# A change to a kernel

A Trainium2 kernel in raw Bass. Each change is traced through the code before it is run; then its result is given, and at the end why.

## The inputs

From the reference program:

~~~python
D_MODEL = 1024
BATCH = 1
SEQ = 256
DEPTH = 2
N_A = DEPTH // 2
N_B = DEPTH - N_A
CONV_WIDTH = 31
N_HEADS = 8
HEAD_DIM = 64
V_DIM = 2 * HEAD_DIM
QK_WIDTH = 2 * N_HEADS * HEAD_DIM
V_WIDTH = N_HEADS * V_DIM
N_BUCKETS = 32
MAX_DISTANCE = 128
Q_BLOCK = 128
N_EXPERTS = 16
N_GROUPS = 4
EXPERTS_PER_GROUP = N_EXPERTS // N_GROUPS
TOP_K = 2
D_EXPERT = 512
ALPHA = (2.0 * DEPTH) ** 0.25
BETA = (8.0 * DEPTH) ** -0.25
LN_EPS = 1e-5
DEPTH_2 = 1
ATTN_HEADS = 8
ATTN_KV_GROUPS = 2
IDX_HEADS = 4
IDX_DIM = 64
TOPK_MAX = 256
NUM_BUCKETS = 32
HGRN_HEADS = 4
HGRN_DIM = 128
HGRN_CHUNK = 64
CONV_W = 512
CONV_K = 3
D_FF = 4 * D_MODEL
ATTN_W = ATTN_HEADS * HEAD_DIM
KV_W = ATTN_KV_GROUPS * HEAD_DIM
HGRN_W = HGRN_HEADS * HGRN_DIM
N_BRANCH = 3
EPS = 1e-6
SPLITS = (ATTN_W, KV_W, KV_W,
          IDX_HEADS * IDX_DIM, IDX_DIM, IDX_HEADS,
          HGRN_W, HGRN_W, HGRN_W, HGRN_W,
          CONV_W, CONV_W, CONV_W,
          N_BRANCH * D_MODEL)
def setup_inputs(seed=0):
    out = dict(first_inputs(seed))
    for name, value in second_inputs(seed + 1).items():
        if name != "x":
            out[name + "_2"] = value
    return out
def setup_inputs(seed=0):
    import zlib
    import numpy as np
    out = dict(_drawn_inputs(seed))
    spreads = {}
    factors = {'b_subln_g': 2.743,
     'q_norm_g_2': 8.0,
     'k_norm_g_2': 8.0,
     'hgrn_norm_g_2': 8.0,
     'ln_mlp_g_2': 3.355}
    for name, (base, spread) in spreads.items():
        noise = np.random.default_rng([zlib.crc32(name.encode()), seed]).standard_normal(out[name].shape)
        drawn = base * np.exp(spread * noise) if base else spread * noise
        out[name] = __import__('jax').numpy.asarray(drawn.astype(out[name].dtype))
    for name, factor in factors.items():
        out[name] = (out[name] * factor).astype(out[name].dtype)
    return out
~~~

## The kernel

This version passes the check below. Parts that the changes do not touch are left out, as marked.

~~~python
from contextlib import ExitStack
import math
import concourse.bass as bass
from concourse import mybir
F32 = mybir.dt.float32
I32 = mybir.dt.int32
ALU = mybir.AluOpType
ACT = mybir.ActivationFunctionType
AX = mybir.AxisListType.X
P = 128
D = 1024
T = 256
NT = T // P
KD = D // P
HALF = 512
RING = 4
# ... lines 17 to 22 stand in the diff
EXPERTS = 16
GROUPS = 4
PER_GROUP = EXPERTS // GROUPS
SLOTS = P
STEPS = GROUPS + 1
STEP_BLOCKS = 3 * PER_GROUP
ALPHA = (2.0 * LAYERS) ** 0.25
LN_EPS = 1e-5
RMS_EPS = 1e-6
# ... lines 32 to 36 left out
HH = 4
# ... lines 38 to 40 left out
BIAS_LINE = 512
# ... lines 42 to 44 left out
R_CLG, R_CLB, R_BDW, R_MIXG, R_MIXB, R_FFNG, R_FFNB, R_MIX2, R_MLP2, R_CW2 = (
    0, 8, 16, 24, 40, 56, 72, 88, 96, 104)
R_ROWS = 116
def program(nc, a, out):
    ctx = ExitStack()
    with ctx:
# ... lines 51 to 53 left out
        def sem(name):
            if name not in sems:
                sems[name] = ctx.enter_context(nc.semaphore(name))
            return sems[name]
        ring = sb("ring", [P, RING, BLK])
        xtok = sb("xtok", [P, NT, D])
        xT = sb("xT", [P, KD, T])
        res = sb("res", [P, NT, D])
        rows = [sb(f"rows{i}", [P, 2, D]) for i in range(2)]
        ident = sb("ident", [P, P])
        ones = sb("ones", [P, P])
        mean_w = sb("mean_w", [P, P])
# ... lines 66 to 70 left out
        params = sb("params", [P, P])
        pcol = sb("pcol", [P, R_ROWS])
        wdw = sb("wdw", [P, CONV * KD])
# ... lines 74 to 83 left out
        tables = sb("tables", [33, 2 * HEADS])
# ... lines 85 to 92 left out
            def take(*shape):
                n = math.prod(shape)
                view = arena[:, at[0]:at[0] + n]
                at[0] += n
                assert at[0] <= ARENA, at[0]
                names = "abc"[:len(shape)]
                if len(shape) > 1:
                    view = view.rearrange(f"p ({' '.join(names)}) -> p {' '.join(names)}",
                                          **dict(zip(names, shape)))
                return view
            take.at = at
            return take
        take = carve(0)
# ... lines 106 to 111 stand in the diff
        squares = take(KD, T)
        cstd = take(2, T)
        wst = take(2, P)
        onehot = take(BIAS_LINE)
        line = take(BIAS_LINE)
        shifted = take(2, HEADS * T)
        reverse = take(P)
        take = carve(0)
# ... lines 120 to 126 left out
        y_sb = take(STEPS, D)
        take = carve(0)
        kT = take(KD, T)
        qT = take(KD, T)
        vtok = take(NT, D)
        bias1 = take(HEADS, T)
# ... lines 133 to 136 left out
        otok = take(NT, D)
        osq = take(D)
        take = carve(0)
        akv = take(NT, HALF)
        qaT = take(4, T)
        bias2 = take(HEADS, T)
        mb0 = take(HEADS, P)
# ... lines 144 to 185 left out
        take = carve(0)
# ... lines 187 to 235 left out
        lines = nc.dram_tensor("bias_lines", (2 * HEADS, BIAS_LINE), F32, kind="Internal")
        biases = nc.dram_tensor("biases", (P, 2, HEADS * T), F32, kind="Internal")
# ... lines 238 to 241 left out
        def use(label, b):
            uses[label] = (b, count[b], 0)
            count[b] += 1
# ... lines 245 to 257 left out
        def bank(label):
            return banks[uses[label][0]]
        def claim(pe, label, i=0):
            if uses[label][1] or uses[label][2]:
                pe.wait_ge(bank_free[uses[label][0]], nth(label, i))
        def ready(eng, label, i=0):
            eng.wait_ge(bank_ready[uses[label][0]], nth(label, i) + 1)
        def freed(eng, label, i=0):
            eng.wait_ge(bank_free[uses[label][0]], nth(label, i) + 1)
        def full(ins, label):
            ins.then_inc(bank_ready[uses[label][0]], 1)
        def free(ins, label):
            ins.then_inc(bank_free[uses[label][0]], 1)
        def use_transposes(name):
            for b in range(4):
                use((name, b), 4 + b)
        def use_moe(l):
            use(("router", l), 4)
            use(("rank", l), 5)
            for c in range(KD):
                use(("gather", l, c), c % 4)
            for b in range(2):
                use(("gather_over", l, b), b)
            for b in range(3):
                use(("slotsT", l, b), 4 + b)
            use(("slot_gates", l), 7)
            loop = []
            for e in range(PER_GROUP):
                loop += [(("gate", l, e), e % 2 * 2), (("up", l, e), e % 2 * 2 + 1), (("hT", l, e), 4 + e % 2)]
            loop += [(("y", l, 0), 6), (("y", l, 1), 7)]
            use_loop(loop, STEPS)
            for t in range(NT):
                for h in range(2):
                    use(("scatter", l, t, h), 2 * t + h)
        lin = [0]
        def use_lin(label):
# ... lines 294 to 313 stand in the diff
        use_transposes("ln0")
        use_moe(0)
        use_transposes("ln1")
        for n in range(KD):
            use_lin(("k", n))
        for n in range(KD):
            use_lin(("q", n))
        for half in range(2):
            for t in range(NT):
                use_lin(("v", half, t))
        units = [(qt, h) for qt in range(NT) for h in range(HEADS)]
        for u, (qt, h) in enumerate(units):
            use_lin(("s", u))
            use(("pT", u), 4 + u % 2)
            if h % 4 == 0:
                use(("o", qt, h // 4), 6 + h // 4)
        use_transposes("o")
        for half in range(2):
# ... lines 332 to 339 left out
        for b in range(2):
            use(("qaT", b), 4 + b)
        use("kaT", 6)
        use("iqT", 7)
        use("ikT", 4)
# ... lines 345 to 349 left out
        for qt in range(NT):
            for b in range(2):
                use(("is", qt, b), 5 + b)
# ... lines 353 to 355 left out
        for qt in range(NT):
            for u in range(4):
                use_lin(("s2", qt, u))
                for j in range(2):
                    use(("p2T", qt, u, j), 4 + j)
            use(("o2", qt), 6 + qt)
        for b in range(2):
            use(("yaT", b), 4 + b)
# ... lines 364 to 394 left out
        def add(label, src, cols, read, per=0):
# ... lines 396 to 403 left out
        for half in range(2):
            for k, kind in enumerate(("a", "g")):
                add(("pw1", kind, half), wide(w1, k * D + half * HALF, HALF), HALF, ("pw1", kind, half, NT - 1))
        for half in range(2):
            add(("pw2", half), wide(a["a_w_pw2"][0], half * HALF, HALF), HALF, ("pw2", half, NT - 1))
        MOE_ORDER = [("gate", 0), ("up", 0)]
# ... lines 410 to 424 left out
        for half in range(2):
            add(("k", half), wide(wkv, half * HALF, HALF), HALF, ("k", 4 * half + 3))
        for half in range(2):
            add(("q", half), wide(wq, half * HALF, HALF), HALF, ("q", 4 * half + 3))
        for half in range(2):
            add(("v", half), wide(wkv, D + half * HALF, HALF), HALF, ("v", half, NT - 1))
        for half in range(2):
# ... lines 432 to 440 left out
        for name, c0 in (("cc", C_CC), ("ch", C_CH), ("cb", C_CB)):
# ... lines 442 to 449 left out
        MLP_ORDER = [("mu", 0), ("mu", 1), ("md", 0), ("md", 1)]
        assert len(MLP_ORDER) == RING
        for kind, j in MLP_ORDER:
# ... lines 453 to 458 left out
        def landed(pe, label, i=0):
            b = blocks[label]
            pe.wait_ge(slot_landed[b["slot"]], 16 * (b["turn"] + 1) + 16 * b["per"] * i)
        def was_read(eng, label, i=0):
# ... lines 463 to 472 left out
        def skipped(eng, sems_, labels):
            for label in labels:
                last = (ready if sems_ is bank_ready else freed)
# ... lines 476 to 481 left out
        def _(sp):
# ... lines 483 to 499 left out
            for l in range(LAYERS):
                n0 = blocks[("gate", l, 0)]["n"]
                for j in range(STEP_BLOCKS):
                    kind, e = MOE_ORDER[j]
                    loop_end[n0 + (STEPS - 1) * STEP_BLOCKS + j] = ((kind, l, e), STEPS - 1)
            def load_expert(l, j, group):
                kind, e = MOE_ORDER[j]
                w = a[f"moe_w_{kind}"][l].rearrange("e (k p) n -> p e k n", p=P)
                load((kind, l, e), w[:, bass.ds(group * PER_GROUP + e, 1), :, :].rearrange("p e k n -> p (e k) n"))
            def experts(l):
# ... lines 510 to 513 left out
                def rest(i, group, following):
                    for j in range(RING, STEP_BLOCKS):
                        kind, e = MOE_ORDER[j - RING]
# ... lines 517 to 520 left out
                    for j in range(RING):
                        kind, e = MOE_ORDER[j + STEP_BLOCKS - RING]
# ... lines 523 to 530 left out
                with sp.If(more > 0):
                    for j in range(RING):
                        kind, e = MOE_ORDER[j + STEP_BLOCKS - RING]
# ... lines 534 to 536 left out
                with sp.Else():
                    for kind, e in MOE_ORDER[-RING:]:
                        landed(sp, (kind, l, e), GROUPS - 1)
                        sp.sem_inc(slot_landed[blocks[(kind, l, e)]["slot"]], 16 * STEP_BLOCKS // RING)
# ... lines 541 to 549 left out
            def load_mlp(m, i):
                kind, j = MLP_ORDER[m]
                if kind == "mu":
                    src = wmu[:, :, bass.ds(i * 2 + j, 1), :].rearrange("p k j n -> p k (j n)")
                else:
                    src = wmd[:, bass.ds(i * 2 + j, 1), :, :].rearrange("p j k n -> p (j k) n")
# ... lines 556 to 568 left out
        def _(pool):
            g = nc.gpsimd
            g.memset(ident[:], 0.0).then_inc(sem("c0"), 1)
            g.memset(ones[:], 1.0).then_inc(sem("c0"), 1)
            g.memset(mean_w[:], 1.0 / D).then_inc(sem("consts"), 1)
            g.memset(eps_ln[:], LN_EPS).then_inc(sem("consts"), 1)
            g.memset(one1, 1.0).then_inc(sem("consts"), 1)
            g.memset(eps_rms[:], RMS_EPS).then_inc(sem("consts"), 1)
            pool.wait_ge(sem("c0"), 2)
            g.affine_select(out=ident[:], in_=ident[:], compare_op=ALU.not_equal, fill=1.0, base=0,
                            pattern=[[-1, P]], channel_multiplier=1).then_inc(sem("ident"), 1)
# ... lines 580 to 583 left out
            g.memset(hpad[:, :, 0:CONV - 1], 0.0).then_inc(sem("hpad0"), 1)
            g.affine_select(out=earlier[:], in_=ones[:], compare_op=ALU.is_gt, fill=0.0, base=0,
                            pattern=[[1, P]], channel_multiplier=-1).then_inc(sem("consts"), 1)
            g.affine_select(out=lower_e[:], in_=ones[:, 0:16].rearrange("p (a b) -> p a b", a=4),
                            compare_op=ALU.is_gt, fill=0.0, base=0,
                            pattern=[[1, 4], [-1, 4]], channel_multiplier=0).then_inc(sem("consts"), 1)
            g.iota(iota[:], pattern=[[1, STEPS * SLOTS]], base=0, channel_multiplier=0,
                   allow_small_or_imprecise_dtypes=True).then_inc(sem("consts"), 1)
            g.iota(index_g[:], pattern=[[1, GROUPS]], base=0, channel_multiplier=0,
                   allow_small_or_imprecise_dtypes=True).then_inc(sem("consts"), 1)
            g.iota(first_g[:], pattern=[[-1, GROUPS]], base=GROUPS, channel_multiplier=0,
                   allow_small_or_imprecise_dtypes=True).then_inc(sem("consts"), 1)
            for n, b in enumerate(LEVELS):
                m = blockmask[:, n, :].rearrange("p (c b) -> p c b", b=b)
                src = ones[:].rearrange("p (c b) -> p c b", b=b)
                g.affine_select(out=m, in_=src, compare_op=ALU.is_ge, fill=0.0, base=0,
# ... lines 600 to 606 left out
            def tok(n):
# ... lines 608 to 610 left out
                gr = r[:, 0:1, :].broadcast_to([P, NT, D])
                br = r[:, 1:2, :].broadcast_to([P, NT, D])
# ... lines 613 to 618 left out
            def load_rows(n):
                l = n // 2
                gsrc, bsrc = (a["ln_mix_g"], a["ln_mix_b"]) if n % 2 == 0 else (a["ln_ffn_g"], a["ln_ffn_b"])
                for k, src in enumerate((gsrc, bsrc)):
                    pool.dma_start(rows[n % 2][:, k, :], src[l:l + 1, :].broadcast_to([P, D]))\
                        .then_inc(sem(f"rows{n}"), 16)
            def experts(l):
                def copy(i):
                    g.tensor_copy(xg[:], xg_all[:, :, bass.ds(i * SLOTS, SLOTS)]).then_inc(sem(f"xg{l}"), 1)
# ... lines 628 to 631 left out
                copy(0)
                def next_copy(i):
                    ready(pool, ("up", l, PER_GROUP - 1), i - 1)
                    copy(i)
                more = spilled(pool, l)
                with pool.Fori(1, GROUPS) as i:
                    next_copy(i)
                with pool.If(more > 0):
                    next_copy(GROUPS)
# ... lines 641 to 646 stand in the diff
            for table in range(2):
                pool.dma_start(shifted[:, table, :].rearrange("p (h k) -> p h k", h=HEADS),
                               bass.AP(lines, table * HEADS * BIAS_LINE, [[1, P], [BIAS_LINE, HEADS], [1, T]]))\
                    .then_inc(sem("shifted"), 16)
            tok(0)
            experts(0)
            tok(1)
            pool.wait_ge(sem("biases"), 16)
# ... lines 655 to 657 left out
            pool.dma_start(bias1.rearrange("p h k -> p (h k)"), biases.ap()[:, 0, :]).then_inc(sem("bias1"), 16)
# ... lines 659 to 664 left out
            pool.dma_start(bias2.rearrange("p h k -> p (h k)"), biases.ap()[:, 1, :]).then_inc(sem("bias2"), 16)
# ... lines 666 to 676 left out
            for qt in range(NT):
# ... lines 678 to 683 left out
                am = iscore[:, qt:qt + 1, 0:n].broadcast_to([P, HEADS, n])
                g.tensor_tensor(mb[qt], bias2[:, :, P - qt * P:T], am, ALU.add).then_inc(sem("mb"), 1)
        @blk.scalar
        def _(act):
            s = nc.scalar
            def par(dst, src, name):
                act.dma_start(dst, src).then_inc(sem(name), 16)
            def chunks(v):
                return v.rearrange("l (c p) -> (l c) p", p=P)
            for r0, src in ((R_CLG, a["a_ln_g"]), (R_CLB, a["a_ln_b"]), (R_BDW, a["a_b_dw"]),
                            (R_MIXG, a["ln_mix_g"]), (R_MIXB, a["ln_mix_b"]), (R_FFNG, a["ln_ffn_g"]),
                            (R_FFNB, a["ln_ffn_b"]), (R_MIX2, a["ln_mix_g_2"]), (R_MLP2, a["ln_mlp_g_2"]),
                            (R_CW2, a["conv_w_2"][0])):
                src = chunks(src)
                par(params[r0:r0 + src.shape[0], :], src, "par_rows")
# ... lines 699 to 705 stand in the diff
            par(tables[0:32, 0:HEADS], a["rel_bias"], "par_tables")
            par(tables[0:32, HEADS:], a["rel_bias_2"], "par_tables")
            par(onehot[0:33, :], a["bucket_onehot"], "par_tables")
            par(lamb[:].rearrange("p a b -> p (a b)"),
                a["b_lambda"].rearrange("o a b -> o (a b)").broadcast_to([P, 4 * HD]), "par_gains")
            par(subg[:], a["b_subln_g"].broadcast_to([P, VD]), "par_gains")
            par(qg[:], a["q_norm_g_2"].broadcast_to([P, HD]), "par_gains")
            par(kg[:], a["k_norm_g_2"].broadcast_to([P, HD]), "par_gains")
            par(hng[:], a["hgrn_norm_g_2"].broadcast_to([P, VD]), "par_gains")
            def copy(dst, src):
                return s.activation(dst, src, ACT.Copy)
            def evac_T(name, dst, gain=None, shift=None):
                for b in (0, 2):
                    ready(act, (name, b))
                    for c in (2 * b, 2 * b + 1):
                        src = bank((name, b))[:, c % 2 * T:c % 2 * T + T]
                        if gain is None:
                            last = copy(dst[:, c, :], src)
                        elif shift is None:
                            last = s.activation(dst[:, c, :], src, ACT.Copy, scale=pcol[:, gain + c:gain + c + 1])
                        else:
                            last = s.activation(dst[:, c, :], src, ACT.Identity,
                                                scale=pcol[:, gain + c:gain + c + 1],
                                                bias=pcol[:, shift + c:shift + c + 1])
                    free(last, (name, b))
            def std(n, eps):
                for t in range(NT):
# ... lines 733 to 764 stand in the diff
            free(s.activation(cstd[:, 0, :], bank("conv_var")[:, 0:T], ACT.Sqrt, bias=eps_ln[:]), "conv_var")
            act.wait_ge(sem("conv_normal"), 1)
# ... lines 767 to 772 stand in the diff
                for c in range(0, KD, 2):
                    ready(act, ("gather", l, c))
                    free(copy(xg_all[:, c, 0:HALF], bank(("gather", l, c))[:]), ("gather", l, c))
                ready(act, ("gather_over", l, 0))
                free(copy(xg_all[:, 0:4, HALF:], bank(("gather_over", l, 0))[:].rearrange("p (c n) -> p c n", c=4)),
                     ("gather_over", l, 0))
                ready(act, ("slotsT", l, 0))
                free(copy(slots_T[:, 0:2, :], bank(("slotsT", l, 0))[:].rearrange("p (c n) -> p c n", c=2)),
                     ("slotsT", l, 0))
                def step(i):
                    for e in range(PER_GROUP):
# ... lines 784 to 786 left out
                        free(copy(hxT[:, e % 2, :, :], bank(("hT", l, e))[:].rearrange("p (j n) -> p j n", j=4)),
                             ("hT", l, e))
                    ready(act, ("y", l, 0), i)
                    free(copy(y_sb[:, bass.ds(i, 1), 0:HALF].rearrange("p o n -> p (o n)"), bank(("y", l, 0))[:]),
                         ("y", l, 0))
                more = spilled(act, l)
                with act.Fori(0, GROUPS) as i:
# ... lines 794 to 799 left out
            evac_T("ln0", xT, R_MIXG, R_MIXB)
            act.wait_ge(sem("biases"), 16)
            experts(0)
            std("ln1", eps_ln)
            evac_T("ln1", xT, R_FFNG, R_FFNB)
            for name, dst in (("k", kT), ("q", qT)):
                for n in range(0, KD, 2):
                    ready(act, (name, n))
                    free(copy(dst[:, n, :], bank((name, n))[:, 0:T]), (name, n))
            for half in range(2):
                ready(act, ("v", half, 0))
                free(copy(vtok[:, 0, half * HALF:(half + 1) * HALF], bank(("v", half, 0))[:]), ("v", half, 0))
            act.wait_ge(sem("lam_dot"), 1)
            s.activation(lam[:, 2:4], lam[:, 0:2], ACT.Exp).then_inc(sem("lam_exp"), 1)
            def weights(u):
# ... lines 815 to 817 left out
                for m in range(2):
                    s.activation(prob[:, u % 2, m, 0:n], logit[:, u % 2, m, 0:n], ACT.Exp,
                                 bias=dneg[:, u % 2, m:m + 1], accum_out=dsum[:, u % 2, m:m + 1])\
                     .then_inc(sem("dexp"), 1)
            def weights_T(u):
                qt, h = units[u]
                ready(act, ("pT", u))
                free(copy(diffT[:, u % 2, 0:qt + 1, :],
# ... lines 826 to 855 left out
            s.activation(qkstd, qkms, ACT.Sqrt, scale=1.0 / HD, bias=eps_rms[:]).then_inc(sem("qk_std"), 1)
# ... lines 857 to 873 left out
            s.activation(ez, ez, ACT.Exp, scale=-1.0).then_inc(sem("hz"), 1)
            act.wait_ge(sem("hz"), 2)
            s.activation(ez, ez, ACT.Ln, bias=one1[:]).then_inc(sem("hz"), 1)
            s.activation(kk, zf, ACT.Sigmoid, scale=-1.0).then_inc(sem("hk"), 1)
# ... lines 878 to 890 left out
            def weights2(qt, u):
# ... lines 892 to 894 left out
                for j in range(2):
                    s.activation(s2[:, u % 2, j, 0:n], s2[:, u % 2, j, 0:n], ACT.Exp,
                                 bias=aneg[:, u % 2, j:j + 1],
# ... lines 898 to 911 left out
            free(copy(yaT[:, 0:2, :], bank(("yaT", 0))[:].rearrange("p (c t) -> p c t", c=2)), ("yaT", 0))
# ... lines 913 to 916 left out
            free(copy(att01, bank("lev01")[:].rearrange("p (h t) -> p h t", h=HH)), "lev01")
# ... lines 918 to 920 left out
            for t in range(NT):
                act.wait_ge(sem("hms"), t + 1)
                s.activation(hstd[:, t, :], hms[:, t, :], ACT.Sqrt, scale=1.0 / VD, bias=eps_rms[:])\
                 .then_inc(sem("hstd"), 1)
            freed(act, ("yaT", 1))
            for j in range(6):
                for t in range(NT):
                    ready(act, ("gates", j, t))
                    free(s.activation(gates[:, j, t, :], bank(("gates", j, t))[:], ACT.Sigmoid), ("gates", j, t))
            ready(act, ("yhT", 0))
            free(copy(yhT[:, 0:2, :], bank(("yhT", 0))[:].rearrange("p (c t) -> p c t", c=2)), ("yhT", 0))
            evac_T("mixed", xT)
            mean_square("rm1", "mixed_in", (1, 2))
            evac_T("rm1", xT, R_MLP2)
            with act.Fori(0, 4) as i:
                for j in range(2):
# ... lines 937 to 940 left out
                    free(copy(mhT[:, j, :, 0:P], bank(("mT", j, 0))[:].rearrange("p (c n) -> p c n", c=4)),
                         ("mT", j, 0))
        CONSTS = 9
        NORMS = {"ln0": 0, "ln1": 1, "ln2": 2, "ln3": 3}
        @blk.tensor
        def _(pe):
            mm, tr = nc.tensor.matmul, nc.tensor.transpose
            def transposes(name, src):
                for b in range(4):
                    claim(pe, (name, b))
                    for c in (2 * b, 2 * b + 1):
                        for t in range(NT):
                            at = c % 2 * T + t * P
                            last = tr(bank((name, b))[:, at:at + P], src[:, t, c * P:(c + 1) * P], ident[:])
                    full(last, (name, b))
# ... lines 956 to 969 stand in the diff
                    claim(pe, (name, n0 + n))
                    landed(pe, label)
                    for k in range(KD):
                        last = mm(bank((name, n0 + n))[:, 0:T], block(label)[:, k, n * P:(n + 1) * P], xT[:, k, :],
                                  start=k == 0, stop=k == KD - 1)
                    full(last, (name, n0 + n))
# ... lines 976 to 981 stand in the diff
            pe.wait_ge(sem("par_taps"), 16 * 2)
            claim(pe, "taps")
            for n in range(2):
                last = tr(bank("taps")[:, n * 124:(n + 1) * 124], wst[0:124, n, :], ident[0:124, 0:124])
            full(last, "taps")
            pe.wait_ge(sem("consts"), CONSTS)
            pe.wait_ge(sem("table_ahead"), 1)
# ... lines 989 to 1011 stand in the diff
                for q in range(4):
# ... lines 1013 to 1026 stand in the diff
            def norm_T(name):
                pe.wait_ge(sem(f"{name}_xhat"), NT)
                transposes(name, res)
                have_T(name)
            def experts(l):
                n = f"ln{2 * l}"
                claim(pe, ("router", l))
                pe.wait_ge(sem("par_router"), 32)
                for t in range(NT):
                    for k in range(KD):
                        last = mm(bank(("router", l))[:, t * EXPERTS:(t + 1) * EXPERTS], xT[:, k, t * P:(t + 1) * P],
                                  rw[:, k, :], start=k == 0, stop=k == KD - 1)
                full(last, ("router", l))
                claim(pe, ("rank", l))
                pe.wait_ge(sem(f"in_group{l}"), 1)
                r = bank(("rank", l))
                mm(r[:, 0:4], earlier[:], in_group[:, 0, :], start=True, stop=True)
                mm(r[:, 4:8], ones[:], in_group[:, 0, :], start=True, stop=False)
                mm(r[:, 4:8], earlier[:], in_group[:, 1, :], start=False, stop=True)
                mm(r[:, 8:12], ones[:], in_group[:, 0, :], start=True, stop=False)
                full(mm(r[:, 8:12], ones[:], in_group[:, 1, :], start=False, stop=True), ("rank", l))
                pe.wait_ge(sem(f"slots{l}"), NT)
                pe.wait_ge(sem(f"{n}_tok"), 2)
                for c in range(KD):
                    claim(pe, ("gather", l, c))
                    for t in range(NT):
                        last = mm(bank(("gather", l, c))[:], xtok[:, t, c * P:(c + 1) * P], sel_slots[:, t, 0:HALF],
                                  start=t == 0, stop=t == NT - 1)
                    full(last, ("gather", l, c))
                for b in range(2):
                    claim(pe, ("gather_over", l, b))
                    for c in range(4):
                        for t in range(NT):
                            last = mm(bank(("gather_over", l, b))[:, c * P:(c + 1) * P],
                                      xtok[:, t, (4 * b + c) * P:(4 * b + c + 1) * P], sel_slots[:, t, HALF:],
                                      start=t == 0, stop=t == NT - 1)
                    full(last, ("gather_over", l, b))
                for b in range(3):
                    claim(pe, ("slotsT", l, b))
                    for st in range(2 * b, min(2 * b + 2, STEPS)):
                        for t in range(NT):
                            last = tr(bank(("slotsT", l, b))[:, st % 2 * T + t * P:st % 2 * T + (t + 1) * P],
                                      sel_slots[:, t, st * P:(st + 1) * P], ident[:])
                    full(last, ("slotsT", l, b))
                claim(pe, ("slot_gates", l))
                pe.wait_ge(sem(f"gates4_{l}"), 1)
                for st in range(STEPS):
                    for t in range(NT):
                        last = mm(bank(("slot_gates", l))[:, st * PER_GROUP:(st + 1) * PER_GROUP],
                                  sel_slots[:, t, st * P:(st + 1) * P], gates4[:, t, :], start=t == 0, stop=t == NT - 1)
                full(last, ("slot_gates", l))
                def step(i):
                    def into(kind, e):
# ... lines 1080 to 1306 left out
            def mlp(i, first=False, last_=False):
                for j in range(2):
                    for t in range(NT):
                        claim(pe, ("mu", j, t), i)
                        landed(pe, ("mu", j), i)
                        for k in range(KD):
                            last = mm(bank(("mu", j, t))[:], xT[:, k, t * P:(t + 1) * P], block(("mu", j))[:, k, :],
                                      start=k == 0, stop=k == KD - 1)
                        full(last, ("mu", j, t))
                for j in range(2):
                    for t in range(NT):
                        claim(pe, ("mT", j, t), i)
                        pe.wait_ge(sem("mh"), 4 * i + 2 * j + t + 1)
                        for c in range(4):
                            last = tr(bank(("mT", j, t))[:, c * P:(c + 1) * P], mh[:, j, t, c * P:(c + 1) * P], ident[:])
                        full(last, ("mT", j, t))
                    landed(pe, ("md", j), i)
                    for t in range(NT):
                        freed(pe, ("mT", j, t), i)
                        for h in range(2):
                            if first and j == 0:
                                claim(pe, ("md", t, h))
                            for k in range(4):
                                last = mm(bank(("md", t, h))[:], mhT[:, j, k, t * P:(t + 1) * P],
                                          block(("md", j))[:, k, h * HALF:(h + 1) * HALF],
                                          start=first and j == 0 and k == 0, stop=last_ and j == 1 and k == 3)
                    last.then_inc(sem("md_read"), 1)
            mlp(0, first=True)
            with pe.Fori(1, 3) as i:
# ... lines 1336 to 1338 left out
        def _(dve):
            v = nc.vector
            chain = [0]
            def link(ins):
                chain[0] += 1
                ins.then_inc(sem("dve_chain"), 1)
                dve.wait_ge(sem("dve_chain"), chain[0])
            def evac_T(name, dst, gain=None, shift=None):
                for b in (1, 3):
                    ready(dve, (name, b))
                    for c in (2 * b, 2 * b + 1):
                        src = bank((name, b))[:, c % 2 * T:c % 2 * T + T]
                        if gain is None:
                            last = v.tensor_copy(dst[:, c, :], src)
                        elif shift is None:
                            last = v.tensor_scalar(dst[:, c, :], src, pcol[:, gain + c:gain + c + 1], None, ALU.mult)
                        else:
                            last = v.tensor_scalar(dst[:, c, :], src, pcol[:, gain + c:gain + c + 1],
                                                   pcol[:, shift + c:shift + c + 1], ALU.mult, ALU.add)
                    free(last, (name, b))
            def bcast(x, *shape):
# ... lines 1360 to 1407 stand in the diff
                for t in range(NT):
                    ready(dve, ("pw2", half, t))
                    r = res[:, t, half * HALF:(half + 1) * HALF]
                    free(v.tensor_tensor(r, r, bank(("pw2", half, t))[:], ALU.add), ("pw2", half, t))
            def layer_norm(n):
                for t in range(NT):
                    for h in range(2):
                        ins = v.bn_stats(stats[:, t, h, :], res[:, t, h * HALF:(h + 1) * HALF])
                    link(ins)
# ... lines 1417 to 1428 left out
            def experts(l):
                freed(dve, ("router", l))
                if l == 0:
                    dve.wait_ge(sem("par_router"), 32)
                    dve.wait_ge(sem("consts"), CONSTS)
# ... lines 1434 to 1519 left out
                for t in range(NT):
                    for h in range(2):
                        ready(dve, ("scatter", l, t, h))
                        cols = slice(h * HALF, (h + 1) * HALF)
                        ins = v.scalar_tensor_tensor(res[:, t, cols], xtok[:, t, cols], ALPHA,
# ... lines 1525 to 1531 left out
            dve.wait_ge(sem("biases"), 16)
# ... lines 1533 to 1598 left out
            for half in range(2):
                for t in range(NT):
                    cols = slice(half * HALF, (half + 1) * HALF)
# ... lines 1602 to 1622 left out
            for t in range(NT):
# ... lines 1624 to 1628 left out
                ins = v.tensor_reduce(qkms[:, t, 8:10], asq[:, 0:P].rearrange("p (h d) -> p h d", h=2), AX, ALU.add)
                if t == 0:
                    link(ins)
            ins.then_inc(sem("qk_ms"), 1)
            dve.wait_ge(sem("qk_std"), 1)
            link(v.reciprocal(qkms, qkstd))
            for t in range(NT):
# ... lines 1636 to 1640 left out
                for twice in range(2):
                    ins = v.tensor_tensor(kd[:, t, :, twice * HD:(twice + 1) * HD], o, bcast(kg[:].unsqueeze(1), 2, HD),
                                          ALU.mult)
            ins.then_inc(sem("qk_norm"), 1)
# ... lines 1645 to 1658 left out
            for qt in range(NT):
# ... lines 1660 to 1664 left out
                for hh in range(1, IDX_HEADS):
                    ins = v.scalar_tensor_tensor(acc, relus[:, hh, 0:n], iws[:, qt, hh:hh + 1], acc, ALU.mult, ALU.add)
                    if hh < IDX_HEADS - 1:
                        link(ins)
                ins.then_inc(sem("isc"), 1)
# ... lines 1670 to 1686 left out
            for c in range(4):
                tap = [pcol[:, R_CW2 + j * 4 + c:R_CW2 + j * 4 + c + 1] for j in range(3)]
# ... lines 1689 to 1730 left out
            def masked_in(n):
                for t in range(NT):
# ... lines 1733 to 1735 left out
                    src = bank(("lev", n, t))[:].rearrange("p (h t) -> p h t", h=HH)
                    free(v.tensor_tensor(attT[:, t] if n == 0 else masked, src, m, ALU.mult), ("lev", n, t))
                    freed(dve, ("lev", n, t))
                    if n:
                        ins = v.tensor_tensor(attT[:, t], attT[:, t], masked, ALU.add)
                        if n == len(LEVELS):
                            ins.then_inc(sem("att"), 1)
# ... lines 1743 to 1745 left out
            def decayed(n, b):
# ... lines 1747 to 1751 left out
                if b > CHUNK:
                    ins = v.tensor_copy(e_[:, :, half:], g_[:, :, half:])
                else:
                    ins = v.tensor_tensor(e_[:, :, half:], g_[:, :, half:], mid, ALU.subtract)
                ins.then_inc(sem("hdiff"), 1)
# ... lines 1757 to 1789 left out
            for br in range(3):
                for t in range(NT):
                    for h in range(2):
# ... lines 1793 to 1798 left out
                        if br:
                            freed(dve, ("branch", br, t, h))
                            ins = v.tensor_tensor(m, m, g_, ALU.add)
                            if (br, t, h) == (2, NT - 1, 1):
                                ins.then_inc(sem("mixed"), 1)
# ... lines 1804 to 1827 left out
            for t in range(NT):
                for h in range(2):
                    cols = slice(h * HALF, (h + 1) * HALF)
                    ins = v.tensor_tensor(res[:, t, cols], xtok[:, t, cols], bank(("md", t, h))[:], ALU.add)
                ins.then_inc(sem("result"), 1)
# ... lines 1833 to 1862 left out
~~~

## The check

Each version is built for the chip and then run in the instruction-level simulator with its race detector on. The run must end, and the outputs must be finite and agree with the reference within bounds. A version can fail by a data race, a semaphore race, a deadlock, NaN or inf, wrong values, a read of memory that it has not written, or a refusal by the build. The simulator fills memory that was never written with NaN and refuses most reads of bytes that still belong to an earlier tile.

## Change 1, to the kernel above

~~~diff
--- before.py
+++ after.py
@@ -17,6 +17,8 @@
 BLK = 4096
 LAYERS = 2
 CONV = 31
+DVE_CHUNKS = ((0, 1, 2, 3), (4, 5))
+PE_CHUNKS = (6, 7)
 HEADS = 8
 HD = 64
 VD = 128
@@ -106,6 +108,7 @@
         glu = take(NT, D)
         gate_in = take(2, HALF)
         b1row = take(2 * D)
+        diag = take(len(PE_CHUNKS), P)
         b2row = take(D)
         hpad = take(KD, CONV - 1 + T)
         conv = take(KD, T)
@@ -294,20 +297,23 @@
             use(label, lin[0] % 4)
             lin[0] += 1
         use_transposes("x")
-        use("params", 6)
-        use("taps", 7)
-        use("line", 5)
         for half in range(2):
             for kind in ("a", "g"):
                 for t in range(NT):
                     use_lin(("pw1", kind, half, t))
+            if half == 0:
+                use("params", 6)
+                use("taps", 7)
+                use("line", 5)
             for b in range(2):
                 use(("glu", half, b), 4 + b)
+        for n, c in enumerate(PE_CHUNKS):
+            use(("tap", c), 4 + n)
+        use("conv_mean", 6)
+        use("conv_var", 7)
         for table in range(2):
             for q in range(4):
                 use(("bias", table, q), 4 + q)
-        use("conv_mean", 6)
-        use("conv_var", 7)
         for half in range(2):
             for t in range(NT):
                 use_lin(("pw2", half, t))
@@ -641,6 +647,12 @@
                 with pool.Else():
                     pool.wait_ge(sem(f"xg{l}"), GROUPS)
                     pool.sem_inc(sem(f"xg{l}"), 1)
+            for half in range(2):
+                for t in range(NT):
+                    freed(pool, ("pw1", "a", half, t))
+                    freed(pool, ("pw1", "g", half, t))
+                    x = glu[:, t, half * HALF:(half + 1) * HALF]
+                    g.tensor_tensor(x, x, gate_in[:, t, :], ALU.mult).then_inc(sem("glu"), 1)
             load_rows(0)
             load_rows(1)
             pool.wait_ge(sem("lines"), 16)
@@ -699,7 +711,7 @@
             taps = a["a_w_dw"][0].rearrange("j (c p) -> (j c) p", p=P)
             for n in range(2):
                 par(wst[0:124, n, :], taps[n * 124:(n + 1) * 124, :], "par_taps")
-            par(b1row, a["a_b_pw1"].broadcast_to([P, 2 * D]), "par_b1")
+            par(b1row[0:1, :], a["a_b_pw1"], "par_b1")
             par(b2row, a["a_b_pw2"].broadcast_to([P, D]), "par_b2")
             par(rw[:], a["router_w"].rearrange("(k p) e -> p k e", p=P), "par_router")
             par(rbias[:], a["router_bias"].rearrange("(o e) -> o e", o=1).broadcast_to([P, EXPERTS]), "par_router")
@@ -733,32 +745,48 @@
                     act.wait_ge(sem(f"{n}_var"), t + 1)
                     s.activation(rstd[:, t, 0:1], mv[:, t, 1:2], ACT.Sqrt, bias=eps[:]).then_inc(sem(f"{n}_std"), 1)
             evac_T("x", xT)
-            ready(act, "params")
-            free(copy(pcol[:], bank("params")[:, 0:R_ROWS]), "params")
-            ready(act, "taps")
-            free(copy(wdw[:], bank("taps")[:, 0:CONV * KD]), "taps")
-            ready(act, "line")
-            free(copy(line[0:2 * HEADS, :], bank("line")[0:2 * HEADS, :]), "line")
-            freed(act, "line")
-            act.dma_start(lines.ap(), line[0:2 * HEADS, :]).then_inc(sem("lines"), 16)
             for half in range(2):
                 for t in range(NT):
-                    freed(act, ("pw1", "g", half, t))
-                    s.activation(gate_in[:, t, :], gate_in[:, t, :], ACT.Sigmoid).then_inc(sem("glu_sig"), 1)
-            for half in range(2):
-                ready(act, ("glu", half, 0))
+                    ready(act, ("pw1", "a", half, t))
+                    free(copy(glu[:, t, half * HALF:(half + 1) * HALF], bank(("pw1", "a", half, t))[:]),
+                         ("pw1", "a", half, t))
+                for t in range(NT):
+                    ready(act, ("pw1", "g", half, t))
+                    if half:
+                        act.wait_ge(sem("glu"), NT)
+                    free(s.activation(gate_in[:, t, :], bank(("pw1", "g", half, t))[:], ACT.Sigmoid),
+                         ("pw1", "g", half, t))
                 if half == 0:
+                    ready(act, "params")
+                    free(copy(pcol[:], bank("params")[:, 0:R_ROWS]), "params")
+                    ready(act, "taps")
+                    free(copy(wdw[:], bank("taps")[:, 0:CONV * KD]), "taps")
+                    ready(act, "line")
+                    free(copy(line[0:2 * HEADS, :], bank("line")[0:2 * HEADS, :]), "line")
+                    freed(act, "line")
+                    act.dma_start(lines.ap(), line[0:2 * HEADS, :]).then_inc(sem("lines"), 16)
                     act.wait_ge(sem("hpad0"), 1)
-                for j in range(2):
-                    last = copy(hpad[:, 4 * half + j, CONV - 1:], bank(("glu", half, 0))[:, j * T:(j + 1) * T])
-                free(last, ("glu", half, 0))
-            for table in range(2):
-                for q in range(4):
-                    ready(act, ("bias", table, q))
-                    free(copy(shifted[:, table, q * HALF:(q + 1) * HALF], bank(("bias", table, q))[:]), ("bias", table, q))
-            for q in range(4):
-                freed(act, ("bias", 1, q))
-            act.dma_start(biases.ap(), shifted).then_inc(sem("biases"), 16)
+                for b in range(1 + half):
+                    ready(act, ("glu", half, b))
+                    for j in range(2):
+                        last = copy(hpad[:, 4 * half + 2 * b + j, CONV - 1:], bank(("glu", half, b))[:, j * T:(j + 1) * T])
+                    free(last, ("glu", half, b))
+            def diagonals(j, first=False):
+                for n, c in enumerate(PE_CHUNKS):
+                    if not first:
+                        act.wait_ge(sem(f"diag{n}_read"), j)
+                    s.activation(diag[:, n, :], ident[:], ACT.Copy, scale=wdw[:, bass.ds(j * KD + c, 1)])\
+                     .then_inc(sem(f"diag{n}"), 1)
+            freed(act, "taps")
+            freed(act, "params")
+            act.wait_ge(sem("ident"), 1)
+            diagonals(0, first=True)
+            with act.Fori(1, CONV) as j:
+                diagonals(j)
+            for c in PE_CHUNKS:
+                ready(act, ("tap", c))
+                free(s.activation(conv[:, c, :], bank(("tap", c))[:, 0:T], ACT.Identity,
+                                  bias=pcol[:, R_BDW + c:R_BDW + c + 1]), ("tap", c))
             freed(act, "conv_mean")
             s.activation(squares, conv, ACT.Square).then_inc(sem("conv_sq"), 1)
             ready(act, "conv_var")
@@ -767,6 +795,9 @@
             for c in range(KD):
                 s.activation(xT[:, c, :], conv[:, c, :], ACT.Silu, scale=pcol[:, R_CLG + c:R_CLG + c + 1],
                              bias=pcol[:, R_CLB + c:R_CLB + c + 1]).then_inc(sem("conv_silu"), 1)
+            for q in range(4):
+                freed(act, ("bias", 1, q))
+            act.dma_start(biases.ap(), shifted).then_inc(sem("biases"), 16)
             def experts(l):
                 ready(act, ("router", l))
                 free(s.activation(aff, bank(("router", l))[:, 0:NT * EXPERTS], ACT.Sigmoid), ("router", l))
@@ -956,14 +987,16 @@
             def have_T(name):
                 for b in range(4):
                     freed(pe, (name, b))
-            def linear_tok(name, label, cols=HALF, src=xT):
+            def linear_tok(name, label, cols=HALF, src=xT, bias=None):
                 for t in range(NT):
                     use_ = (*name, t) if isinstance(name, tuple) else (name, t)
                     claim(pe, use_)
                     landed(pe, label)
                     for k in range(KD):
                         last = mm(bank(use_)[:, 0:cols], src[:, k, t * P:(t + 1) * P], block(label)[:, k, :],
-                                  start=k == 0, stop=k == KD - 1)
+                                  start=k == 0, stop=k == KD - 1 and bias is None)
+                    if bias is not None:
+                        last = mm(bank(use_)[:, 0:cols], ones[0:1, :], bias, start=False, stop=True)
                     full(last, use_)
             def linear_T(name, label, n0=0):
                 for n in range(4):
@@ -976,6 +1009,24 @@
             pe.wait_ge(sem("ident"), 1)
             pe.wait_ge(sem("x_in"), 16)
             transposes("x", xtok)
+            def glu_T(half):
+                pe.wait_ge(sem("glu"), (half + 1) * NT)
+                for b in range(2):
+                    claim(pe, ("glu", half, b))
+                    for j in range(2):
+                        c = 4 * half + 2 * b + j
+                        for t in range(NT):
+                            last = tr(bank(("glu", half, b))[:, j * T + t * P:j * T + (t + 1) * P],
+                                      glu[:, t, c * P:(c + 1) * P], ident[:])
+                    full(last, ("glu", half, b))
+            def pw1(kind, half):
+                c0 = (D if kind == "g" else 0) + half * HALF
+                linear_tok(("pw1", kind, half), ("pw1", kind, half), bias=b1row[0:1, c0:c0 + HALF])
+            have_T("x")
+            pe.wait_ge(sem("consts"), CONSTS)
+            pe.wait_ge(sem("par_b1"), 16)
+            pw1("a", 0)
+            pw1("g", 0)
             pe.wait_ge(sem("par_rows"), 16 * 10)
             claim(pe, "params")
             full(tr(bank("params")[:, 0:R_ROWS], params[0:R_ROWS, :], ident[0:R_ROWS, 0:R_ROWS]), "params")
@@ -989,23 +1040,37 @@
             pe.wait_ge(sem("par_tables"), 16 * 3)
             claim(pe, "line")
             full(mm(bank("line")[0:2 * HEADS, :], tables[:], onehot[0:33, :], start=True, stop=True), "line")
-            def glu_T(half):
-                pe.wait_ge(sem("glu"), (half + 1) * NT)
-                for b in range(2):
-                    claim(pe, ("glu", half, b))
-                    for j in range(2):
-                        c = 4 * half + 2 * b + j
-                        for t in range(NT):
-                            last = tr(bank(("glu", half, b))[:, j * T + t * P:j * T + (t + 1) * P],
-                                      glu[:, t, c * P:(c + 1) * P], ident[:])
-                    full(last, ("glu", half, b))
-            have_T("x")
-            linear_tok(("pw1", "a", 0), ("pw1", "a", 0))
-            linear_tok(("pw1", "g", 0), ("pw1", "g", 0))
-            linear_tok(("pw1", "a", 1), ("pw1", "a", 1))
+            pw1("a", 1)
             glu_T(0)
-            linear_tok(("pw1", "g", 1), ("pw1", "g", 1))
+            pw1("g", 1)
             glu_T(1)
+            def taps(j, start=False, stop=False):
+                for n, c in enumerate(PE_CHUNKS):
+                    pe.wait_ge(sem(f"diag{n}"), j + 1)
+                    ins = mm(bank(("tap", c))[:, 0:T], diag[:, n, :], hpad[:, c, bass.ds(j, T)], start=start, stop=stop)
+                    if stop:
+                        full(ins, ("tap", c))
+                    else:
+                        ins.then_inc(sem(f"diag{n}_read"), 1)
+            for b in range(2):
+                freed(pe, ("glu", 1, b))
+            for c in PE_CHUNKS:
+                claim(pe, ("tap", c))
+            taps(0, start=True)
+            with pe.Fori(1, CONV - 1) as j:
+                taps(j)
+            taps(CONV - 1, stop=True)
+            for n, group in enumerate(DVE_CHUNKS):
+                pe.wait_ge(sem(f"conv{n}"), CONV * len(group))
+            for c in PE_CHUNKS:
+                freed(pe, ("tap", c))
+            for name, src, signal in (("conv_mean", conv, None), ("conv_var", squares, "conv_sq")):
+                if signal:
+                    pe.wait_ge(sem(signal), 1)
+                claim(pe, name)
+                for k in range(KD):
+                    last = mm(bank(name)[:, 0:T], mean_w[:], src[:, k, :], start=k == 0, stop=k == KD - 1)
+                full(last, name)
             pe.wait_ge(sem("reverse"), 2)
             pe.wait_ge(sem("shifted"), 32)
             for table in range(2):
@@ -1013,14 +1078,6 @@
                     claim(pe, ("bias", table, q))
                     full(mm(bank(("bias", table, q))[:], reverse, shifted[:, table, q * HALF:(q + 1) * HALF],
                             start=True, stop=True), ("bias", table, q))
-            pe.wait_ge(sem("conv"), CONV * KD)
-            for name, src, signal in (("conv_mean", conv, None), ("conv_var", squares, "conv_sq")):
-                if signal:
-                    pe.wait_ge(sem(signal), 1)
-                claim(pe, name)
-                for k in range(KD):
-                    last = mm(bank(name)[:, 0:T], mean_w[:], src[:, k, :], start=k == 0, stop=k == KD - 1)
-                full(last, name)
             pe.wait_ge(sem("conv_silu"), KD)
             for half in range(2):
                 linear_tok(("pw2", half), ("pw2", half))
@@ -1360,48 +1417,39 @@
                 return x.broadcast_to([P, *shape])
             v.memset(tables[32:33, :], MASKED).then_inc(sem("table_ahead"), 1)
             evac_T("x", xT)
-            dve.wait_ge(sem("par_b1"), 16)
-            for half in range(2):
-                cols = slice(half * HALF, (half + 1) * HALF)
-                for t in range(NT):
-                    ready(dve, ("pw1", "a", half, t))
-                    free(v.tensor_tensor(glu[:, t, cols], bank(("pw1", "a", half, t))[:], b1row[:, cols], ALU.add),
-                         ("pw1", "a", half, t))
-                for t in range(NT):
-                    ready(dve, ("pw1", "g", half, t))
-                    free(v.tensor_tensor(gate_in[:, t, :], bank(("pw1", "g", half, t))[:],
-                                         b1row[:, D + half * HALF:D + (half + 1) * HALF], ALU.add),
-                         ("pw1", "g", half, t))
-                for t in range(NT):
-                    dve.wait_ge(sem("glu_sig"), half * NT + t + 1)
-                    v.tensor_tensor(glu[:, t, cols], glu[:, t, cols], gate_in[:, t, :], ALU.mult)\
-                        .then_inc(sem("glu"), 1)
-                ready(dve, ("glu", half, 1))
-                if half == 0:
-                    dve.wait_ge(sem("hpad0"), 1)
-                for j in range(2):
-                    last = v.tensor_copy(hpad[:, 4 * half + 2 + j, CONV - 1:], bank(("glu", half, 1))[:, j * T:(j + 1) * T])
-                free(last, ("glu", half, 1))
-            for half in range(2):
-                for b in range(2):
-                    freed(dve, ("glu", half, b))
+            ready(dve, ("glu", 0, 1))
+            dve.wait_ge(sem("hpad0"), 1)
+            for j in range(2):
+                last = v.tensor_copy(hpad[:, 2 + j, CONV - 1:], bank(("glu", 0, 1))[:, j * T:(j + 1) * T])
+            free(last, ("glu", 0, 1))
             freed(dve, "params")
             freed(dve, "taps")
-            for c in range(KD):
-                v.tensor_scalar(conv[:, c, :], hpad[:, c, 0:T], wdw[:, c:c + 1], pcol[:, R_BDW + c:R_BDW + c + 1],
-                                ALU.mult, ALU.add).then_inc(sem("conv"), 1)
-            with dve.Fori(1, CONV) as j:
-                for c in range(KD):
-                    dve.wait_ge(sem("conv"), (j - 1) * KD + c + 1)
-                    v.scalar_tensor_tensor(conv[:, c, :], hpad[:, c, bass.ds(j, T)], wdw[:, bass.ds(j * KD + c, 1)],
-                                           conv[:, c, :], ALU.mult, ALU.add).then_inc(sem("conv"), 1)
+            for n, group in enumerate(DVE_CHUNKS):
+                for b in range(2):
+                    freed(dve, ("glu", n, b))
+                for c in group:
+                    v.tensor_scalar(conv[:, c, :], hpad[:, c, 0:T], wdw[:, c:c + 1], pcol[:, R_BDW + c:R_BDW + c + 1],
+                                    ALU.mult, ALU.add).then_inc(sem(f"conv{n}"), 1)
+                with dve.Fori(1, CONV) as j:
+                    for k, c in enumerate(group):
+                        dve.wait_ge(sem(f"conv{n}"), (j - 1) * len(group) + k + 1)
+                        v.scalar_tensor_tensor(conv[:, c, :], hpad[:, c, bass.ds(j, T)], wdw[:, bass.ds(j * KD + c, 1)],
+                                               conv[:, c, :], ALU.mult, ALU.add).then_inc(sem(f"conv{n}"), 1)
             ready(dve, "conv_mean")
-            dve.wait_ge(sem("conv"), CONV * KD)
+            for n, group in enumerate(DVE_CHUNKS):
+                dve.wait_ge(sem(f"conv{n}"), CONV * len(group))
+            for c in PE_CHUNKS:
+                freed(dve, ("tap", c))
             free(v.tensor_tensor(conv, conv, bcast(bank("conv_mean")[:, 0:T].unsqueeze(1), KD, T), ALU.subtract),
                  "conv_mean")
             freed(dve, "conv_var")
             link(v.reciprocal(cstd[:, 1, :], cstd[:, 0, :]))
             v.tensor_tensor(conv, conv, bcast(cstd[:, 1:2, :], KD, T), ALU.mult).then_inc(sem("conv_normal"), 1)
+            for table in range(2):
+                for q in range(4):
+                    ready(dve, ("bias", table, q))
+                    free(v.tensor_copy(shifted[:, table, q * HALF:(q + 1) * HALF], bank(("bias", table, q))[:]),
+                         ("bias", table, q))
             dve.wait_ge(sem("par_b2"), 16)
             link(v.scalar_tensor_tensor(res[:], xtok[:], ALPHA, bcast(b2row.unsqueeze(1), NT, D), ALU.mult, ALU.add))
             for half in range(2):
~~~

### Trace

1. Hunks in order:
   - Constants: `DVE_CHUNKS` covers 0..5, `PE_CHUNKS` covers 6, 7.
   - Arena: `diag = take(2, P)`, 256 fp32 per partition (1 KiB).
   - Bank uses: params/taps/line move after half 0 of pw1; new `("tap", c)` on banks 4 and 5; conv_mean/conv_var move before bias.
   - Pool: takes the GLU multiply, incrementing `glu`.
   - ACT DMA: `b1row` is loaded on one partition.
   - ACT: evacuates pw1, takes most glu copies, builds diagonals, evacuates taps; the biases store moves after Silu.
   - PE: bias matmul, reordered pw1, tap loop, conv statistics before the bias tables.
   - DVE: loses the GLU work, convolves six chunks under `conv0`/`conv1`, evacuates bias tables.

2. Does the bank order declared match PE order? Bank 4: x, glu0, glu1, tap6, bias, bias. PE issues `glu_T(0)`, `glu_T(1)`, `taps`, then bias: same. Bank 5: x, line, glu0, glu1, tap7, bias; line comes before `pw1("a", 1)` and `glu_T(0)`: same. Bank 6: x, params, conv_mean, bias, and bank 7: x, taps, conv_var, bias. Banks 0-3: a0 on 0,1, g0 on 2,3, a1 on 0,1, g1 on 2,3, matching the `pw1` calls. The `claim` counts therefore line up with their frees.

3. Bias matmul: `mm(bank(use_)[:, 0:cols], ones[0:1, :], bias, start=False, stop=True)`. The stationary is [1,128], the moving operand [1,512], the output [128,512], one bank. The eight preceding matmuls open with start at k == 0, and the final one no longer stops when a bias follows. Column start is 0, 512, 1024 or 1536 of 2048. The bytes come from `par(b1row[0:1, :], ...)`, and `pe.wait_ge(sem("par_b1"), 16)` precedes. `ones` is complete because `ident` waited `c0` at 2. `CONSTS` = 9: four memsets, earlier, lower_e, iota, index_g, first_g. Only row 0 is written; every printed later read of b1row is row 0.

4. GLU, half 0. ACT copies bank a into `glu`, then Sigmoid from bank g into `gate_in`. Pool's `freed` on both waits for those writes, multiplies two SBUF operands into SBUF, and raises `glu` to 1, 2. PE waits `(half + 1) * NT` = 2. In half 1, ACT overwrites `gate_in` only after `act.wait_ge(sem("glu"), NT)`, so Pool's reads of half 0 are over; Pool's half 1 cannot increment before ACT's new sigmoids. Final value 4. Pool touches no PSUM.

5. Could this order lock up? ACT after g0 waits params, taps, line: PE issues them directly after g0, needing only DMAs already issued from ACT's own queue, plus `table_ahead`. ACT then waits glu0, for which PE needs `glu` 2, already reachable, and `pw1("a", 1)` needs ACT's half 0 frees on banks 0 and 1. ACT half 1 takes a1, then g1 after `glu_T(0)`. Pool reaches `lines` only after half 1; the stores it wants were issued by ACT in half 0. No cycle.

6. hpad. DVE fills chunks 2,3; ACT fills 0,1, then 4..7 with `range(1 + half)`. All eight chunks are covered. Both engines waited `hpad0`. DVE group 0 waits both glu0 frees, group 1 both glu1 frees; PE waits both glu1 frees before touching 6 and 7.

7. Diagonal handshake. j = 0: ACT writes both diagonals, `diag0` = `diag1` = 1; `taps(0)` waits 1, then increments each read semaphore to 1. j = 1: ACT waits read >= 1, writes, giving 2; PE waits 2. At j = 15 ACT waits 15, PE waits 16. At j = 30 ACT waits 30; reads counted are taps 0 through 29, which is 30. PE's loop is 1..29 and `taps(CONV - 1, stop=True)` waits 31, signalling `full` instead. The slot is never rewritten under a read, and no later increment can precede its handshake.

8. Values and accumulation. The diagonal is symmetric, so the product is wdw times `hpad[:, c, j:j+256]`; j = 30 ends at column 286, the width. Chunks 6 and 7 accumulate in separate banks, so one start cannot clear the other's written bits, in line with the Trainium skill's PSUM page. No other matmul hits banks 4 or 5 in the interval. The Identity evacuation adds `R_BDW + c`. `wdw` and `pcol` are covered by `freed(act, "taps")` and `freed(act, "params")`, `ident` by its own wait. A per-partition scale with Copy already appears in `evac_T`; here only the offset is a loop register, as DVE's scalar operand already was.

9. DVE loops. Group 0: initial four increments, j = 1 waits 1..4, j = 30 waits 117..120, final 124. Group 1: final 62. PE and DVE wait `CONV * len(group)` = 124 and 62. Same-engine read-after-write is covered per chunk.

10. Statistics. PE waits all six DVE chunks and both tap frees, then conv_mean. DVE subtracts in place; ACT squares after `freed(act, "conv_mean")`. conv_var waits `conv_sq`, so DVE's normalising multiply follows the squares' reads through `freed(dve, "conv_var")`. `eps_ln` is ordered for ACT through PE's consts wait. Silu overwrites `xT` after every pw1 matmul signalled.

11. Bias tables. PE waits `reverse` and `shifted` 32, with banks 6 and 7 freed by the mean subtract and Sqrt. DVE copies back after each `ready`; table 1 claims need table 0's frees, which DVE gives after `conv_normal`, which nothing in bias blocks. ACT stores only after all four table 1 frees, on each bank later than table 0's. ACT, DVE and Pool still wait `biases` before their later uses.

12. Removed DVE waits on `par_b1` and `glu_sig` belong to moved work. What the first carve takes from the arena grows by 1 KiB; ARENA is left out, so whether it still fits is not shown. Net new semaphores are four (six added, two gone); the total is not printed. Later arena views remain behind the `biases` waits and the PE chain.

13. No fault survives. The riskiest new access is ACT's rewrite of `diag`, closed by `act.wait_ge(sem(f"diag{n}_read"), j)`. The residual risk is the unseen arena and semaphore totals, and the register-offset scale. The forecast is a pass.

Verdict before the run: it passes the check (chance of passing: 85 in 100).

### Result

The version passed the check.

## Why change 1 passed

A near version deadlocked:

~~~text
DeadlockException: Deadlock detected!
simulate(): machine quiescent with 14 timeline(s) still parked — deadlock:
  Core 0: PE waits for ACT, ACT waits for PE.
  The program has branches, so an instruction said to be still to come may never run.
  Core 0: PE is stuck at I-1624 (Matmult, kernel.py:1019): bank5_free (Sem113) is 1 and must be >= 2. ACT I-874 (Activation, kernel.py:728) would add 1, but comes 7 instructions after I-864, where ACT is stuck; 47 more instructions would add to it.
[cut]
~~~

From that version to this one:

~~~diff
--- before.py
+++ after.py
@@ -762,4 +762,8 @@
                     ready(act, "taps")
                     free(copy(wdw[:], bank("taps")[:, 0:CONV * KD]), "taps")
+                    ready(act, "line")
+                    free(copy(line[0:2 * HEADS, :], bank("line")[0:2 * HEADS, :]), "line")
+                    freed(act, "line")
+                    act.dma_start(lines.ap(), line[0:2 * HEADS, :]).then_inc(sem("lines"), 16)
                     act.wait_ge(sem("hpad0"), 1)
                 for b in range(1 + half):
@@ -768,8 +772,4 @@
                         last = copy(hpad[:, 4 * half + 2 * b + j, CONV - 1:], bank(("glu", half, b))[:, j * T:(j + 1) * T])
                     free(last, ("glu", half, b))
-            ready(act, "line")
-            free(copy(line[0:2 * HEADS, :], bank("line")[0:2 * HEADS, :]), "line")
-            freed(act, "line")
-            act.dma_start(lines.ap(), line[0:2 * HEADS, :]).then_inc(sem("lines"), 16)
             def diagonals(j, first=False):
                 for n, c in enumerate(PE_CHUNKS):
~~~

The easiest place to break is bank 5. Its declared order is `("x", 1)`, `line`, `("glu", 0, 1)`, and PE issues its work in that order. `claim` before `("glu", 0, 1)` therefore needs `bank5_free` at 2: DVE's free of `("x", 1)` and ACT's free of `line`.

ACT also waits for PE to produce the half 1 gates, and PE issues `pw1("g", 1)` only after `glu_T(0)`. So ACT must free `line` before it waits for those gates. Here `free(copy(line[0:2 * HEADS, :], bank("line")[0:2 * HEADS, :]), "line")` stands inside `if half == 0:`, ahead of every half 1 wait. The kernel before the change evacuated `line` ahead of its half loop.

The near version put that copy after the loop over both halves. Its message shows PE's I-1624 with `bank5_free` at 1 where 2 is needed, and names ACT's I-874 as an instruction that would add 1, 7 instructions after the stuck I-864. I-864 is likely the wait for `("pw1", "g", 1, 0)` ahead of the first half 1 Sigmoid. I-874 is likely the copy that frees `("glu", 1, 1)`, because in the near version that is the first ACT instruction after this wait to add to bank 5's free count; the `line` copy, whose free the claim counts on, stands after it. The message names neither label.

The rule comes from the code: a bank's next claim waits for all its earlier frees, while each engine takes its own instructions in written order.

The trace in hindsight. The forecast was right. Step 5 decided it, with step 2's list for bank 5: ACT waits "params, taps, line" after half 0's gates and before the glu copies, so no cycle forms. Step 5 left the key edge implicit. For `glu_T(0)` it names only `glu` at 2, although the claim of `("glu", 0, 1)` also needs ACT's free of `line`. Step 2 covers that only by saying the counts line up. The counts 124 and 62, the handshake's 30 and the nine constants recount. Step 12 left the arena and semaphore totals open, and step 13 the scale at a register offset; the build and the run settle these for the checker. Behaviour on a chip is not run.

To carry over. When evacuations that share a PSUM bank move between engines or loop trips, list for each claim the engine that gives the preceding free, and check that this engine does not first wait on work the claiming engine issues after that claim.
